# Two-layer transformer with convolutional and differential attention and routed experts

A Trainium2 kernel in raw Bass, and a series of changes to it. Each change is traced through the code, then its result is given.

Layer 0 mixes tokens by grouped attention and a 31-tap convolution, layer 1 by differential attention, and each layer ends in a router and 32 experts whose rows are gathered in blocks of 64. SP streams weights, PE multiplies and transposes into eight PSUM banks, ACT and DVE evacuate and compute, and Pool does rope products, convolution adds and the indirect gathers. Mixer buffers, `hTf` and the three-slot expert weight ring reuse the same SBUF bytes at different times, placed by `Region.take` at fixed offsets. Every order between engines, and between a DMA and an engine, comes from explicit semaphore counts. Pool also zero-fills the last 1,024 rows of each `y_dram` and signals that on `s_y0`, 16 per fill.

## The inputs

The reference program's inputs, by name, type and shape:

~~~text
x: float32 [1, 512, 1024]
norm_mix: float32 [2, 1024]
norm_ffn: float32 [2, 1024]
norm_final: float32 [1024]
ev_w_in: float32 [1, 1024, 1792]
ev_q_norm: float32 [1, 64]
ev_k_norm: float32 [1, 64]
ev_conv_w: float32 [1, 31, 512]
ev_conv_b: float32 [1, 512]
ev_gn_g: float32 [1, 512]
ev_gn_b: float32 [1, 512]
ev_w_out: float32 [1, 1024, 1024]
od_w_in: float32 [1, 1024, 3072]
od_lam_q1: float32 [1, 64]
od_lam_k1: float32 [1, 64]
od_lam_q2: float32 [1, 64]
od_lam_k2: float32 [1, 64]
od_subln: float32 [1, 128]
od_w_out: float32 [1, 1024, 1024]
rel_bias: float32 [32, 8]
moe_w_group: float32 [2, 1024, 4]
moe_b_group: float32 [2, 4]
moe_w_expert: float32 [2, 1024, 32]
moe_b_expert: float32 [2, 32]
moe_w1: float32 [2, 32, 1024, 512]
moe_w3: float32 [2, 32, 1024, 512]
moe_w2: float32 [2, 32, 512, 1024]
~~~

## The kernel

This version passes the check below. Parts that the changes do not touch are left out, as marked.

~~~python
import math
P = 128
T, D = 512, 1024
TT, KD = T // P, D // P
DEPTH = 2
HD = 64
A_HEADS, A_KV = 8, 2
A_HEADS_PER_KV = A_HEADS // A_KV
CONV_W = 31
C_HEADS = 8
NG, NPG, NE = 4, 8, 32
FH = 512
FK = FH // P
HH = FH // 2
SLOT = 64
NBLK = NE + 2 * T // SLOT
RING = 3
LAM_INIT = 0.8 - 0.6 * math.exp(-0.3 * 1)
NB_L0, NB_L1 = 6, 8
REL = 1024
RB_W = T + 3 * P
C_COLS = {}
# ... lines 23 to 28 left out
C_W = _at
P_COLS = {}
# ... lines 31 to 36 left out
P_W = _at
def build(nc, x, consts, params, bucket, norm_final, ev_w_in, ev_w_out, od_w_in, od_w_out, w1, w3, w2, out):
# ... lines 39 to 43 left out
    ALU, ACT, AX = mybir.AluOpType, mybir.ActivationFunctionType, mybir.AxisListType.X
    ctx = ExitStack()
    with ctx:
# ... lines 47 to 49 left out
            def __init__(self, at, size):
                self.at, self.end = at, at + size
            def take(self, name, shape, dt=F32):
                n = size_of[dt]
                for s in shape[1:]:
                    n *= s
                n = (n + 31) // 32 * 32
                t = nc.alloc_sbuf_tensor_at(name, shape, dt, offset=self.at)
                self.at += n
                assert self.at <= self.end, name
                return t
        KB = 1024
        ctx.enter_context(nc.sbuf_tensor("arena", [P, (nc.sbuf_usable_end - base) // 4 - 64], F32))
# ... lines 63 to 69 left out
        X = keep.take("X", [P, TT, D])
        CT = keep.take("CT", [P, C_W])
        PR = keep.take("PR", [P, P_W])
# ... lines 73 to 75 left out
        def cst(name):
            a, w = C_COLS[name]
            return CT[:, a:a + w]
        def par(name):
            a, w = P_COLS[name]
            return PR[:, a:a + w]
        rows = Region(rows_at, 16 * KB)
        HN = rows.take("HN", [P, TT, D])
        PT = Region(rows_at, 16 * KB).take("PT", [P, 2, TT, T])
# ... lines 85 to 100 left out
        YG = Region(ring_at + 96 * KB, 32 * KB).take("YG", [P, 2 * TT, D])
        gfin = Region(ring_at, 4 * KB).take("gfin", [P, D])
        m0 = Region(ring_at + 32 * KB, 112 * KB)
        hi0, lo0 = m0.take("hi0", [P, KD, T], F32R), m0.take("lo0", [P, KD, T], F32R)
        raw0 = m0.take("raw0", [P, 2, 4, 512])
        whi0, wlo0 = m0.take("whi0", [P, 4, 512], F32R), m0.take("wlo0", [P, 4, 512], F32R)
        zqk = m0.take("zqk", [P, TT, 640])
        v0 = m0.take("v0", [P, TT, P])
        sg0 = m0.take("sg0", [P, 4, T])
        hpad = m0.take("hpad", [P, 4, T + CONV_W - 1])
        kvT = sg0[:, 0:2, :]
        ctmp = Region(ring_at + 96 * KB, 8 * KB).take("ctmp", [P, 4, T])
        qT0 = m0.take("qT0", [P, 4, T])
        kz0 = m0.take("kz0", [P, A_KV, 2, T])
        m1 = Region(ring_at, 144 * KB)
        raw1 = m1.take("raw1", [P, 2, 4, 512])
        whi1, wlo1 = m1.take("whi1", [P, 4, 512], F32R), m1.take("wlo1", [P, 4, 512], F32R)
        hi1, lo1 = m1.take("hi1", [P, KD, T], F32R), m1.take("lo1", [P, KD, T], F32R)
        qT1 = m1.take("qT1", [P, 8, T])
        kT1 = m1.take("kT1", [P, 8, T])
        v1 = m1.take("v1", [P, TT, D])
        kz1 = m1.take("kz1", [P, 2, 2, T])
        Wb = m1.take("Wb", [P, 2, RB_W])
# ... lines 124 to 135 left out
        slotsel = tl.take("slotsel", [P, 8, SLOT])
        blksel = tl.take("blksel", [P, 8, NBLK + 1])
        sm = Region(small_at, 8 * KB)
        mx = sm.take("mx", [P, 64])
# ... lines 140 to 145 left out
        sm = Region(small_at, 8 * KB)
        logT = sm.take("logT", [NG + NE, T])
        lg = sm.take("lg", [P, TT, NG + NE])
        g8 = sm.take("g8", [P, TT, 8])
        gm = sm.take("gm", [P, TT, 8])
        gi = sm.take("gi", [P, TT, 8], U32)
        em = sm.take("em", [P, TT, 8])
        ei = sm.take("ei", [P, TT, 8], U32)
        r4 = sm.take("r4", [P, 12, TT])
        ohg = sm.take("ohg", [P, TT, NG])
        elw = sm.take("elw", [P, TT, NG, NPG])
        elg = sm.take("elg", [P, TT, NPG])
        eid = sm.take("eid", [P, TT, 2])
        OH = sm.take("OH", [P, TT, 2, NE])
# ... lines 160 to 175 left out
        B = [ctx.enter_context(nc.psum_tensor(f"bank{i}", [P, 512], F32)) for i in range(8)]
        hn_dram = [nc.dram_tensor(f"hn_dram{l}", (T, D), F32, kind="Internal").ap() for l in range(DEPTH)]
        y_dram = [nc.dram_tensor(f"y_dram{l}", (NBLK * SLOT, D), F32, kind="Internal").ap() for l in range(DEPTH)]
        skew_dram = nc.dram_tensor("skew_dram", (8, P, REL), F32, kind="Internal").ap()
        def sem(name):
            return ctx.enter_context(nc.semaphore(name))
# ... lines 182 to 211 left out
        def sems2(name):
            return [sem(f"{name}_{l}") for l in range(DEPTH)]
# ... lines 214 to 231 left out
        FEATURE_MAJOR = {1, 2, 3, 6, 7, 8, 9}
        def stage(G):
            return (raw0, whi0, wlo0) if G < NB_L0 else (raw1, whi1, wlo1)
# ... lines 235 to 290 left out
        def swapped_halves(ap):
            return ap.rearrange("p (h two s) -> p h two s", two=2, s=16)
        def bcast(ap, n):
            return ap.unsqueeze(2).broadcast_to([ap.shape[0], ap.shape[1], n])
        conv_w = par("convw").rearrange("p (c w) -> p c w", c=4)
        DVE_CHUNKS = 2
# ... lines 297 to 299 left out
        def load_bias(eng, h):
            src = bass.AP(skew_dram.tensor, h * P * REL + P - 1, [[REL - 1, P], [1, RB_W]])
            eng.dma_start(Wb[:, h % 2, :], src).then_inc(s_wb[h % 2], 16)
        @block.sync
        def _(sp):
# ... lines 305 to 309 left out
            sp.wait_ge(s_line, 2)
            sp.dma_start(skew_dram, line[:, :].unsqueeze(1).broadcast_to([8, P, REL])).then_inc(s_line_st, 16)
            load_group(sp, 1)
            def load_w13(l, s, e):
                src = slice(e, e + 1) if isinstance(e, int) else bass.ds(e, 1)
                for j, w in enumerate((w1, w3)):
                    sp.dma_start(W13[s][:, j, :, :], w[l, src].rearrange("e (k p) f -> p (e k) f", p=P)
                                 ).then_inc(s_w13[l][s], 16)
            def load_w2(l, s, e):
                src = slice(e, e + 1) if isinstance(e, int) else bass.ds(e, 1)
                sp.dma_start(W2[s][:, :, :], w2[l, src].rearrange("e (k p) d -> p (e k) d", p=P)
                             ).then_inc(s_w2[l][s], 16)
            for l in range(DEPTH):
                if l == 0:
                    for G in (2, 3, 4, 5):
                        load_group(sp, G)
                        if G == 3:
                            load_w13(0, 0, 0)
                else:
                    tot = sp.snap(sp.value_load(blkI[0:1, NE:NE + 1], min_val=NE, max_val=NBLK))
                    sp.wait_ge(s_g2[0], tot)
                    for G in range(NB_L0, NB_L0 + NB_L1 - 1):
# ... lines 332 to 335 left out
                            for h in range(2):
                                load_bias(sp, h)
                    for h in range(2, C_HEADS):
                        sp.wait_ge(s_mx[1], 8 * (h - 1))
                        load_bias(sp, h)
                    load_group(sp, NB_L0 + NB_L1 - 1)
                sp.wait_ge(s_gdone, 4 * (NB_L0 if l == 0 else NB_L0 + NB_L1))
                if l == 1:
                    load_w13(1, 0, 0)
                load_w2(l, 0, 0)
                load_w13(l, 1, 1)
                sp.wait_ge(s_hnst, 16 * l + 16)
                load_w2(l, 1, 1)
                load_w13(l, 2, 2)
                sp.wait_ge(s_lgps, l + 1)
                sp.wait_ge(s_xg[l], 16)
                load_w2(l, 2, 2)
                sp.wait_ge(s_bst, 2 * l + 2)
                def refill(s, e):
                    done = sp.snap(sp.value_load(blkI[0:1, slice(e - 2, e - 1) if isinstance(e, int) else bass.ds(e - 2, 1)],
                                                 min_val=1, max_val=NBLK))
                    sp.wait_ge(s_g1[l], done * 2)
                    load_w13(l, s, e)
                    sp.wait_ge(s_g2[l], done)
                    load_w2(l, s, e)
# ... lines 361 to 363 left out
                for e in range(NE // RING * RING, NE):
                    refill(e % RING, e)
            tot = sp.snap(sp.value_load(blkI[0:1, NE:NE + 1], min_val=NE, max_val=NBLK))
            sp.wait_ge(s_g2[1], tot)
            sp.dma_start(gfin[:, :], norm_final.rearrange("(a d) -> a d", a=1).broadcast_to([P, D])).then_inc(s_gfin, 16)
            sp.wait_ge(s_out, 16 * TT)
        @block.tensor
        def _(pe):
# ... lines 372 to 387 left out
            def mixer0():
                transposes(0)
                pe.wait_ge(s_lo, KD)
                def kv_transposes():
                    for j in range(2):
                        pe.wait_ge(s_kvT, j + 1)
                        for t in range(TT):
                            last = pe.transpose(B[6 + j][:, t * P:t * P + P], kvT[:, j, t * P:t * P + P], ident)
                        last.then_inc(s_kvtr, 1)
                for G in range(4):
                    dense(pe, G, hi0, lo0, {3: kv_transposes} if G == 2 else None)
                pe.wait_ge(s_gfree[0], 8)
                pe.wait_ge(s_gfree[1], 8)
# ... lines 401 to 406 left out
                N = A_HEADS * TT
# ... lines 408 to 451 left out
            def mixer1():
# ... lines 453 to 458 left out
                def mean_squares(h):
                    pe.wait_ge(s_osq, h + 1)
                    if h >= 1:
                        pe.wait_ge(s_ors, h)
                    pe.matmul(B[7][:, :], cst("mean128"), osq[:, :], start=True, stop=True).then_inc(s_ms, 1)
                N = C_HEADS * TT
# ... lines 465 to 495 left out
            def router(l):
                w = par("wr").rearrange("p (l k n) -> p l k n", l=DEPTH, k=KD)
                def logits(k):
                    pe.wait_ge(s_hfa if k % 2 else s_hfd, KD // 2 * l + k // 2 + 1)
                    return pe.matmul(B[0][0:NG + NE, :], w[:, l, k, :], hTf[:, k, :], start=k == 0, stop=k == KD - 1)
                transposes(2 * l + 1, {k: (lambda k=k: logits(k - 2)) for k in range(2, KD)})
                logits(KD - 2)
                logits(KD - 1).then_inc(s_lgps, 1)
                pe.wait_ge(s_lgT, l + 1)
                for t in range(TT):
                    last = pe.transpose(B[1][:, t * 64:t * 64 + NG + NE], logT[:, t * P:t * P + P], ident[0:NG + NE, 0:NG + NE])
                last.then_inc(s_lgtr, 1)
                pe.wait_ge(s_M, l + 1)
                pe.wait_ge(s_cbf, 3)
                for t in range(TT):
                    for u in range(t + 1):
                        last = pe.matmul(B[2][:, t * NE:t * NE + NE], cbf[:, 0 if u == t else 1, :], Mb[:, u, :],
                                         start=u == 0, stop=u == t)
                last.then_inc(s_rank, 1)
                for t in range(TT):
                    last = pe.matmul(B[3][0:NE, 0:1], Mb[:, t, :], cbf[:, 1, 0:1], start=t == 0, stop=t == TT - 1)
                last.then_inc(s_cnt, 1)
                pe.wait_ge(s_nb, l + 1)
                pe.matmul(B[4][:, 0:NE + 1], nbb[:, :], cbf[0:NE, 2, 0:NE + 1], start=True, stop=True).then_inc(s_cnt, 1)
                pe.wait_ge(s_sel, l + 1)
                for j in range(8):
                    last = pe.matmul(B[5][0:SLOT, 0:NBLK + 1], slotsel[:, j, :], blksel[:, j, :], start=j == 0, stop=j == 7)
                last.then_inc(s_idx, 1)
            def experts(l):
                pe.wait_ge(s_tabs, l + 1)
                def row_transposes():
                    pe.transpose(B[0][:, 0:P], xg2[:, 0:P], ident)
                    for k in range(1, KD):
                        last = pe.transpose(B[0][:, k * SLOT:k * SLOT + SLOT], xg[:, k * P:k * P + P], ident[0:SLOT, 0:SLOT])
                    return last
                def hidden_transposes(c):
                    bank = B[(2, 5)[c]]
                    pe.transpose(bank[:, 0:P], hh2[:, 2 * c * P:2 * c * P + P], ident)
                    return pe.transpose(bank[:, SLOT:2 * SLOT], hh[:, (2 * c + 1) * P:(2 * c + 2) * P], ident[0:SLOT, 0:SLOT])
                def expert(e, s, use):
# ... lines 536 to 538 left out
                    with pe.Fori(b0, b1) as b:
# ... lines 540 to 547 left out
                        for c in range(2):
                            pe.wait_ge(s_h[l], 2 * b + c + 1)
                            hidden_transposes(c).then_inc(s_htr[l], 1)
                            if c == 0:
                                pe.wait_ge(s_xg[l], 16 * b + 32)
                                row_transposes().then_inc(s_xtr[l], 1)
                                pe.wait_ge(s_w2[l][s], 16 * use)
# ... lines 555 to 560 left out
                        last.then_inc(s_g2[l], 1)
                pe.wait_ge(s_xg[l], 16)
                row_transposes().then_inc(s_xtr[l], 1)
                with pe.Fori(0, NE // RING) as i:
# ... lines 565 to 574 left out
        def _(act):
# ... lines 576 to 581 left out
            def rms(i, ready):
                act.activation(tabw[:, 0:1], cst("eps6"), ACT.Ln)
                for t in range(TT):
                    act.wait_ge(*ready(t))
                    act.activation(HN[:, t, :], X[:, t, :], ACT.Square, accum_out=stats[:, t:t + 1]).then_inc(s_sq, 1)
                act.wait_ge(s_sq, (TT + 1) * i + TT)
                act.activation(stats[:, 4:8], stats[:, 0:4], ACT.Ln, scale=1.0 / D, bias=cst("eps6")).then_inc(s_sq, 1)
                act.wait_ge(s_sq, (TT + 1) * (i + 1))
                act.activation(stats[:, 8:12], stats[:, 4:8], ACT.Exp, scale=-0.5).then_inc(s_rstd, 1)
            def mixer_input(i, l, hi):
                for k in range(KD):
                    act.wait_ge(s_htps, KD * i + k + 1)
                    act.activation(hi[:, k, :], B[k][:, :], ACT.Copy, scale=par("nmix")[:, l * KD + k:l * KD + k + 1]
                                   ).then_inc(s_hi, 1)
            def splits(G, middle=None, second=None, ks=range(KD)):
                for k in ks:
                    split_hi(act, G, k)
                    if k == 1 and second:
                        second()
                    if k == 3 and middle:
                        middle()
            def evacuate(G, write):
                for a in range(4):
                    act.wait_ge(s_gdone, 4 * G + a + 1)
                    write(a, B[4 * (G % 2) + a]).then_inc(s_gfree[G % 2], 1)
            def mixer0():
# ... lines 608 to 611 left out
                def kv():
                    for a in range(2):
                        act.wait_ge(s_gdone, 4 + 2 * a + 2)
                        act.activation(kvT[:, a, :], B[4 + a][:, :], ACT.Copy).then_inc(s_kvT, 1)
                splits(2, kv)
                act.wait_ge(s_gfree[0], 4)
                act.wait_ge(s_gfree[1], 4)
                act.activation(ropetmp[:, :, :], zqk[:, :, :], ACT.Square).then_inc(s_zsq, 1)
                def head_rstd():
                    act.wait_ge(s_zss, 1)
                    act.activation(ssq[:, :], ssq[:, :], ACT.Ln, scale=1.0 / HD, bias=cst("eps6")).then_inc(s_zsq, 1)
                    act.wait_ge(s_zsq, 2)
                    act.activation(ssq[:, :], ssq[:, :], ACT.Exp, scale=-0.5).then_inc(s_zrs, 1)
                splits(3, lambda: evacuate(2, lambda a, b: act.activation(sg0[:, a, :], b[:, :], ACT.Sigmoid)), head_rstd)
                for j in range(4):
                    if j == 0:
                        act.wait_ge(s_y0, 32)
                    act.wait_ge(s_qktr, j + 1)
                    act.activation(qT0[:, j, :], B[j][:, :], ACT.Copy).then_inc(s_qk, 1)
                act.wait_ge(s_qktr, 5)
                act.wait_ge(s_gfree[1], 8)
                def product(i):
                    w, c = pool_taps[i]
                    if i >= 6:
                        act.wait_ge(s_cadd, i - 5)
                    if w == 0:
                        ins = act.activation(sg0[:, c, :], hpad[:, c, 0:T], ACT.Identity, scale=conv_w[:, c, 0:1], bias=par("convb")[:, c:c + 1])
                    else:
                        ins = act.activation(ctmp[:, i % 4, :], hpad[:, c, w:w + T], ACT.Copy, scale=conv_w[:, c, w:w + 1])
                    ins.then_inc(s_cprod, 1)
                N = A_HEADS * TT
# ... lines 643 to 682 left out
            def mixer1():
# ... lines 684 to 686 left out
                for G in range(7, 12):
                    if G == 7:
                        def mid():
                            evacuate(6, lambda a, b: act.activation(qT1[:, a, :], b[:, :], ACT.Copy, scale=HD ** -0.5))
                    elif G == 9:
                        def mid():
                            evacuate(8, lambda a, b: act.activation(kT1[:, a, :], b[:, :], ACT.Copy))
                    elif G == 11:
                        def mid():
                            evacuate(10, lambda a, b: act.activation(v1[:, a, 0:512], b[:, :], ACT.Copy))
                    else:
                        mid = None
                    splits(G, mid)
                N = C_HEADS * TT
# ... lines 701 to 738 left out
                    if n >= 16 and n % (2 * TT) == 0:
                        for h in range((n - 16) // TT, (n - 16) // TT + 2):
                            act.wait_ge(s_on, h + 1)
                            act.activation(hi1[:, h, :], osb[:, h % 3, :], ACT.Copy, scale=lamt[:, 7:8]).then_inc(s_cathi[1], 1)
                splits(12, ks=range(4, KD))
                splits(13)
            def router(l):
                i = 2 * l + 1
                rms(i, lambda t: (s_mix[l], t + 1 + TT))
                for k in range(1, KD, 2):
                    act.wait_ge(s_htps, KD * i + k + 1)
                    act.activation(hTf[:, k, :], B[k][:, :], ACT.Copy, scale=par("nffn")[:, l * KD + k:l * KD + k + 1]).then_inc(s_hfa, 1)
                act.wait_ge(s_lgps, l + 1)
                act.activation(logT[:, :], B[0][0:NG + NE, :], ACT.Copy).then_inc(s_lgT, 1)
                act.wait_ge(s_rt, 2 * l + 1)
                act.activation(r4[:, 8:12, :].rearrange("p a b -> p (a b)"), g8[:, :, 0:4], ACT.Exp).then_inc(s_gexp, 1)
                act.wait_ge(s_rt, 2 * l + 2)
                act.activation(r4[:, 5, :], r4[:, 4, :], ACT.Exp).then_inc(s_gexp, 1)
            def experts(l):
                act.wait_ge(s_bst, 2 * l + 2)
                tot = act.snap(act.value_load(blkI[0:1, NE:NE + 1], min_val=NE, max_val=NBLK))
                act.activation(r4[:, 11, :], r4[:, 4, :], ACT.Copy).then_inc(s_yev[l], 1)
                act.activation(r4[:, 10, :], r4[:, 4, :], ACT.Copy).then_inc(s_yst[l], 1)
                y = y_dram[l].rearrange("(b s) d -> b s d", s=SLOT)
                with act.Fori(0, tot) as b:
                    for c in range(2):
# ... lines 765 to 774 left out
                    for j in range(2):
                        act.dma_start(y[bass.ds(b, 1), :, j * 512:j * 512 + 512].rearrange("b s n -> (b s) n"),
                                      ysb[j * SLOT:j * SLOT + SLOT, :]).then_inc(s_yst[l], 16)
            for l in range(DEPTH):
                (mixer0, mixer1)[l]()
                router(l)
# ... lines 781 to 786 left out
        def _(dve):
            dve.wait_ge(s_const, 32)
            lp = par("lam").rearrange("p (j d) -> p j d", j=4)
            for j in range(2):
                dve.tensor_tensor_reduce(out=(ssum, rsum)[j][:, :], in0=lp[:, 2 * j, :], in1=lp[:, 2 * j + 1, :], scale=1.0, scalar=0.0,
                                         op0=ALU.mult, op1=ALU.add, accum_out=lamt[:, j:j + 1]).then_inc(s_lam, 1)
            dve.wait_ge(s_lam, 3)
            dve.tensor_tensor(lamt[:, 4:5], lamt[:, 2:3], lamt[:, 3:4], ALU.subtract).then_inc(s_lam, 1)
            dve.wait_ge(s_lam, 4)
            dve.tensor_scalar(lamt[:, 5:6], lamt[:, 4:5], LAM_INIT, None, ALU.add).then_inc(s_lam, 1)
            dve.tensor_scalar(lamt[:, 7:8], par("subln"), 1.0 - LAM_INIT, None, ALU.mult).then_inc(s_lam, 1)
            for j, name in enumerate(("tri", "ones", "triexp")):
                w = C_COLS[name][1]
                dve.tensor_copy(cbf[:, j, 0:w], cst(name)).then_inc(s_cbf, 1)
            def normalise(i):
                dve.wait_ge(s_rstd, i + 1)
                for t in range(TT):
                    dve.tensor_scalar(HN[:, t, :], X[:, t, :], stats[:, 8 + t:9 + t], None, ALU.mult).then_inc(s_hn, 1)
            def mixer_input(i, l, hi, lo):
                for k in range(KD):
                    dve.wait_ge(s_hi, KD * (i // 2) + k + 1)
                    dve.scalar_tensor_tensor(out=lo[:, k, :], in0=B[k][:, :], scalar=par("nmix")[:, l * KD + k:l * KD + k + 1],
                                             in1=hi[:, k, :].bitcast(F32), op0=ALU.mult, op1=ALU.subtract).then_inc(s_lo, 1)
            def splits(G, middle=None, then=None, ks=range(KD)):
                for k in ks:
                    split_lo(dve, G, k)
                    if k == 3 and middle:
                        middle()
                    if then and k in then:
                        then[k]()
            def evacuate(G, write, signal=True):
                for a in range(4):
                    dve.wait_ge(s_gdone, 4 * G + a + 1)
                    write(a, B[4 * (G % 2) + a]).then_inc(s_gfree[G % 2], 1)
            def add_residual(l, half):
                G = (4, 12)[l] + half
                def write(a, b):
                    return dve.tensor_tensor(X[:, a, half * 512:half * 512 + 512], b[:, :], X[:, a, half * 512:half * 512 + 512], ALU.add)
# ... lines 825 to 827 left out
            def mixer0():
# ... lines 829 to 833 left out
                def conv(n):
                    for _ in range(n):
# ... lines 836 to 845 left out
                        else:
                            ins = dve.scalar_tensor_tensor(out=sg0[:, c, :], in0=hpad[:, c, w:w + T], scalar=conv_w[:, c, w:w + 1],
                                                           in1=sg0[:, c, :], op0=ALU.mult, op1=ALU.add)
                        ins.then_inc(s_conv if w < CONV_W - 1 else s_convd, 1)
                        taps_done[0] += 1
                splits(2)
# ... lines 852 to 854 left out
                def head_squares():
                    dve.wait_ge(s_zsq, 1)
                    dve.tensor_reduce(ssq[:, :], ropetmp[:, :, :].rearrange("p t (h d) -> p (t h) d", d=HD), AX, ALU.add).then_inc(s_zss, 1)
                def head_scale():
                    dve.wait_ge(s_zrs, 1)
                    z3 = zqk[:, :, :].rearrange("p t (h d) -> p (t h) d", d=HD)
                    dve.tensor_tensor(z3, z3, bcast(ssq[:, :], HD), ALU.mult).then_inc(s_zn, 1)
# ... lines 862 to 869 left out
                dve.wait_ge(s_zn, 9)
                dve.tensor_tensor(zqk[:, :, :], zqk[:, :, :], ropetmp[:, :, :], ALU.add).then_inc(s_rope, 1)
                dve.wait_ge(s_gfree[0], 8)
                dve.wait_ge(s_zero0, 2)
                evacuate(3, lambda a, b: dve.tensor_tensor(hpad[:, a, 15:15 + T], b[:, :], sg0[:, a, :], ALU.mult))
                dve.wait_ge(s_qktr, 5)
                dve.wait_ge(s_zero0, 1)
                for kv_ in range(A_KV):
                    for o in range(2):
                        dve.tensor_copy(kz0[o * HD:o * HD + HD, kv_, o, :], B[4][kv_ * HD:kv_ * HD + HD, :]).then_inc(s_qk, 1)
                N = A_HEADS * TT
                def normalise_p(m):
                    dve.wait_ge(s_exp[0], m + 1)
                    dve.reciprocal(rsum[:, m:m + 1], ssum[:, m:m + 1]).then_inc(s_rs[0], 1)
                    dve.wait_ge(s_rs[0], m + 1)
                    dve.tensor_scalar(P0[:, m % 3, :], P0[:, m % 3, :], rsum[:, m:m + 1], None, ALU.mult).then_inc(s_pn[0], 1)
                def cat_lo(j):
                    dve.wait_ge(s_cathi[0], j + 1)
                    dve.tensor_tensor(lo0[:, j, :], B[4 + j % 2][:, :], hi0[:, j, :].bitcast(F32), ALU.subtract).then_inc(s_cat[0], 1)
                for n in range(N):
                    dve.wait_ge(s_s[0], n + 1)
                    dve.reduce_max(mx[:, n:n + 1], B[n % 2][:, :], AX).then_inc(s_mx[0], 1)
                    dve.wait_ge(s_mx[0], n + 1)
                    dve.tensor_scalar(nmx[:, n:n + 1], mx[:, n:n + 1], -HD ** -0.5, None, ALU.mult).then_inc(s_nmx[0], 1)
# ... lines 894 to 915 left out
            def mixer1():
# ... lines 917 to 925 left out
                N = C_HEADS * TT
# ... lines 927 to 939 left out
                def head_norm(h):
                    dve.wait_ge(s_orms, h // 2 + 1)
                    dve.tensor_tensor(osb[:, h % 3, :], osb[:, h % 3, :], msum[:, h % 2, :], ALU.mult).then_inc(s_on, 1)
                def head_lo(h):
                    dve.wait_ge(s_cathi[1], h + 1)
                    dve.scalar_tensor_tensor(out=lo1[:, h, :], in0=osb[:, h % 3, :], scalar=lamt[:, 7:8], in1=hi1[:, h, :].bitcast(F32),
                                             op0=ALU.mult, op1=ALU.subtract).then_inc(s_cat[1], 1)
# ... lines 947 to 953 left out
                for n in range(N):
# ... lines 955 to 957 left out
                    for m in range(2):
# ... lines 959 to 962 left out
                        dve.tensor_tensor_reduce(out=Pm[:, n % 2, m, :], in0=B[2 * m + n % 2][:, :], in1=Wb[:, h % 2, o:o + T],
                                                 scale=1.0, scalar=-3.0e38, op0=ALU.add, op1=ALU.max,
                                                 accum_out=mx[:, 2 * n + m:2 * n + m + 1]).then_inc(s_mx[1], 1)
                    dve.wait_ge(s_mx[1], 2 * n + 2)
# ... lines 967 to 973 left out
                        splits(12, ks=range(4))
                    heads(n)
                splits(12, ks=range(4, KD))
                splits(13)
                add_residual(1, 0)
                add_residual(1, 1)
            def router(l):
                i = 2 * l + 1
                normalise(i)
                for k in range(0, KD, 2):
                    dve.wait_ge(s_htps, KD * i + k + 1)
                    dve.tensor_scalar(hTf[:, k, :], B[k][:, :], par("nffn")[:, l * KD + k:l * KD + k + 1], None, ALU.mult
                                      ).then_inc(s_hfd, 1)
                step = [0]
                s_v = s_mv[l]
                def count(ins):
                    step[0] += 1
                    ins.then_inc(s_v, 1)
                def link(ins):
                    step[0] += 1
                    ins.then_inc(s_v, 1)
                    dve.wait_ge(s_v, step[0])
                link(dve.memset(g8[:, :, :], -3.0e38))
                dve.wait_ge(s_lgtr, l + 1)
                lgp = B[1][:, 0:TT * 64].rearrange("p (t n) -> p t n", t=TT)[:, :, 0:NG + NE]
                br = par("br").rearrange("p (l n) -> p l n", l=DEPTH)[:, l, :].unsqueeze(1).broadcast_to([P, TT, NG + NE])
                link(dve.tensor_tensor(lg[:, :, :], lgp, br, ALU.add))
                link(dve.tensor_copy(g8[:, :, 0:NG], lg[:, :, 0:NG]))
                for t in range(TT):
                    (link if t == TT - 1 else count)(dve.max(gm[:, t, :], g8[:, t, :]))
                for t in range(TT):
                    (link if t == TT - 1 else count)(dve.max_index(gi[:, t, :], gm[:, t, :], g8[:, t, :]))
                gf = r4[:, 0, :]
                link(dve.tensor_copy(gf, gi[:, :, 0]))
                dve.tensor_tensor(g8[:, :, 0:NG], lg[:, :, 0:NG], gm[:, :, 0:1].broadcast_to([P, TT, NG]), ALU.subtract
                                  ).then_inc(s_rt, 1)
                it = cst("iota")
                link(dve.tensor_tensor(ohg[:, :, :], it[:, 0:NG].unsqueeze(1).broadcast_to([P, TT, NG]), bcast(gf, NG), ALU.is_equal))
                for t in range(TT):
                    (link if t == TT - 1 else count)(dve.tensor_tensor(elw[:, t, :, :], lg[:, t, NG:NG + NE].rearrange("p (g e) -> p g e", g=NG),
                                           bcast(ohg[:, t, :], NPG), ALU.mult))
                for t in range(TT):
                    (link if t == TT - 1 else count)(dve.tensor_reduce(elg[:, t, :], elw[:, t, :, :].rearrange("p g e -> p e g"), AX, ALU.add))
                for t in range(TT):
                    (link if t == TT - 1 else count)(dve.max(em[:, t, :], elg[:, t, :]))
                for t in range(TT):
                    (link if t == TT - 1 else count)(dve.max_index(ei[:, t, :], em[:, t, :], elg[:, t, :]))
                link(dve.tensor_copy(eid[:, :, :], ei[:, :, 0:2]))
                dve.tensor_tensor(r4[:, 4, :], em[:, :, 1], em[:, :, 0], ALU.subtract).then_inc(s_rt, 1)
                link(dve.scalar_tensor_tensor(out=eid[:, :, :], in0=bcast(gf, 2), scalar=float(NPG), in1=eid[:, :, :],
                                              op0=ALU.mult, op1=ALU.add))
                for j in range(2):
                    (link if j else count)(dve.tensor_tensor(OH[:, :, j, :], it[:, 0:NE].unsqueeze(1).broadcast_to([P, TT, NE]),
                                           bcast(eid[:, :, j], NE), ALU.is_equal))
                dve.tensor_tensor(Mb[:, :, :], OH[:, :, 0, :], OH[:, :, 1, :], ALU.add).then_inc(s_M, 1)
                dve.wait_ge(s_gexp, 2 * l + 1)
                link(dve.tensor_reduce(r4[:, 1, :], r4[:, 8:12, :].rearrange("p a b -> p (a b)").rearrange("p (t g) -> p t g", t=TT), AX, ALU.add))
                link(dve.reciprocal(r4[:, 2, :], r4[:, 1, :]))
                dve.wait_ge(s_gexp, 2 * l + 2)
                link(dve.tensor_scalar(r4[:, 6, :], r4[:, 5, :], 1.0, None, ALU.add))
                link(dve.reciprocal(r4[:, 7, :], r4[:, 6, :]))
                link(dve.tensor_tensor(wgt[:, :, 0], r4[:, 7, :], r4[:, 2, :], ALU.mult))
# ... lines 1036 to 1038 left out
                for j in range(2):
                    (link if j else count)(dve.tensor_tensor(pk[:, :, j, :], OH[:, :, j, :], rp, ALU.mult))
                link(dve.tensor_reduce(rk[:, 0, :], pk[:, :, :, :].rearrange("p t j e -> p (t j) e"), AX, ALU.add))
                dve.wait_ge(s_cnt, 2 * l + 1)
                link(dve.tensor_copy(nbk[:, 0:1], B[3][0:NE, 0:1]))
                link(dve.tensor_tensor(nbk[:, 1:8], nbk[:, 0:1].broadcast_to([NE, 7]), cst("thr")[0:NE, :], ALU.is_gt))
                link(dve.tensor_reduce(nbk[:, 8:9], nbk[:, 1:8], AX, ALU.add))
                link(dve.tensor_scalar(nbk[:, 9:10], nbk[:, 8:9], 1.0, None, ALU.add))
                dve.tensor_copy(nbb[:, :], nbk[:, 9:10].broadcast_to([NE, P])).then_inc(s_nb, 1)
                dve.wait_ge(s_cnt, 2 * l + 2)
                dve.tensor_copy(blkI[:, :], B[4][0:1, 0:NE + 1]).then_inc(s_bst, 1)
                dve.tensor_copy(blkf[:, :], B[4][:, 0:NE + 1]).then_inc(s_bst, 1)
                dve.wait_ge(s_bst, 2 * l + 2)
                link(dve.tensor_tensor(thrm[:, :, :], bcast(rk[:, 0, :], 7), cst("thr").unsqueeze(1).broadcast_to([P, 8, 7]), ALU.is_ge))
                link(dve.tensor_reduce(rk[:, 1, :], thrm[:, :, :], AX, ALU.add))
                bs = blkf[:, 0:NE].unsqueeze(1).broadcast_to([P, 8, NE])
                link(dve.tensor_tensor(pk[:, :, :, :].rearrange("p t j e -> p (t j) e"), OH[:, :, :, :].rearrange("p t j e -> p (t j) e"), bs, ALU.mult))
                link(dve.tensor_reduce(rk[:, 2, :], pk[:, :, :, :].rearrange("p t j e -> p (t j) e"), AX, ALU.add))
                link(dve.tensor_tensor(rk[:, 3, :], rk[:, 2, :], rk[:, 1, :], ALU.add))
                link(dve.scalar_tensor_tensor(out=rk[:, 4, :], in0=rk[:, 1, :], scalar=-float(SLOT), in1=rk[:, 0, :],
                                              op0=ALU.mult, op1=ALU.add))
                link(dve.scalar_tensor_tensor(out=rk[:, 5, :], in0=rk[:, 3, :], scalar=float(SLOT), in1=rk[:, 4, :],
                                              op0=ALU.mult, op1=ALU.add))
                link(dve.tensor_copy(sloti[:, :], rk[:, 5, :]))
                dve.tensor_tensor(slotsel[:, :, :], it.unsqueeze(1).broadcast_to([P, 8, SLOT]), bcast(rk[:, 4, :], SLOT), ALU.is_equal)
                link(dve.tensor_tensor(blksel[:, :, :], it[:, 0:NBLK + 1].unsqueeze(1).broadcast_to([P, 8, NBLK + 1]), bcast(rk[:, 3, :], NBLK + 1), ALU.is_equal))
                for t in range(TT):
                    last = dve.tensor_scalar(blksel[:, 2 * t:2 * t + 2, :], blksel[:, 2 * t:2 * t + 2, :], cst("tok")[:, t:t + 1], None, ALU.mult)
                    if t < TT - 1:
                        count(last)
                last.then_inc(s_sel, 1)
                dve.wait_ge(s_idx, l + 1)
                dve.tensor_copy(idxI[:, :], B[5][0:SLOT, 0:NBLK + 1]).then_inc(s_tabs, 1)
                dve.wait_ge(s_hnst, 16 * l + 16)
                link(dve.memset(xg2[SLOT:P, 0:P], 0.0))
                link(dve.memset(hh2[SLOT:P, 0:P], 0.0))
                link(dve.memset(hh2[SLOT:P, 2 * P:3 * P], 0.0))
                dve.memset(r4[:, 3, :], 0.0).then_inc(s_xT[l], 1)
            def experts(l):
                tot = dve.snap(dve.value_load(blkI[0:1, NE:NE + 1], min_val=NE, max_val=NBLK))
                gain = bcast(par("nffn")[:, l * KD:l * KD + KD], SLOT)
                def rows():
                    dve.tensor_tensor(xT[:, :, :], B[0][:, :].rearrange("p (k s) -> p k s", k=KD), gain, ALU.mult).then_inc(s_xT[l], 1)
# ... lines 1082 to 1090 left out
            def combine(l):
                for t in range(TT):
                    for j in range(2):
# ... lines 1094 to 1096 left out
                        dve.scalar_tensor_tensor(out=X[:, t, :], in0=YG[:, 2 * t + j, :], scalar=wgt[:, t, j:j + 1], in1=X[:, t, :],
                                                 op0=ALU.mult, op1=ALU.add).then_inc(s_mo[l], 1)
            for l in range(DEPTH):
                (mixer0, mixer1)[l]()
                router(l)
                experts(l)
                combine(l)
            normalise(4)
            dve.wait_ge(s_gfin, 16)
            for t in range(TT):
                dve.wait_ge(s_hn, 4 * TT + t + 1)
                dve.tensor_tensor(HN[:, t, :], HN[:, t, :], gfin[:, :], ALU.mult).then_inc(s_hn, 1)
        @block.gpsimd
        def _(pool):
            pool.memset(kz0[:, :, :, :], 0.0).then_inc(s_zero0, 1)
            pool.memset(hpad[:, :, :], 0.0).then_inc(s_zero0, 1)
            pool.memset(qT0[:, :, :], 0.0).then_inc(s_zero0, 1)
            pool.wait_ge(s_zero0, 3)
            for l in range(DEPTH):
                pool.dma_start(y_dram[l][NE * SLOT:NBLK * SLOT, :].rearrange("(a p) d -> p a d", p=P),
                               qT0[:, 0:2, :].rearrange("p a t -> p (a t)").unsqueeze(1).broadcast_to([P, (NBLK - NE) * SLOT // P, D])
                               ).then_inc(s_y0, 16)
            pool.wait_ge(s_const, 32)
            for j, g in enumerate(("qn", "kn")):
                pool.tensor_tensor(gc[:, j, :, :], cst("ropec").rearrange("p (t d) -> p t d", t=TT),
                                   par(g).unsqueeze(1).broadcast_to([P, TT, HD]), ALU.mult).then_inc(s_tab, 1)
                sv = cst("ropes").rearrange("p (t h two s) -> p t h two s", t=TT, two=2, s=16)
                ov = gs[:, j, :, :].rearrange("p t (h two s) -> p t h two s", two=2, s=16)
                gv = swapped_halves(par(g))
                for o in range(2):
                    pool.tensor_tensor(ov[:, :, :, o, :], sv[:, :, :, o, :], gv[:, :, 1 - o, :].unsqueeze(1).broadcast_to([P, TT, 2, 16]),
                                       ALU.mult).then_inc(s_tab2, 1)
            pool.wait_ge(s_zn, 1)
            pool.wait_ge(s_tab2, 4)
            for t in range(TT):
                for j, (a, n) in enumerate(((0, A_HEADS), (A_HEADS, A_KV))):
                    src = zqk[:, t, a * HD:(a + n) * HD].rearrange("p (h g two s) -> p h g two s", g=2, two=2, s=16)
                    dst = ropetmp[:, t, a * HD:(a + n) * HD].rearrange("p (h g two s) -> p h g two s", g=2, two=2, s=16)
                    tab = gs[:, j, t, :].rearrange("p (g two s) -> p g two s", two=2, s=16)
                    for o in range(2):
                        last = pool.tensor_tensor(dst[:, :, :, o, :], src[:, :, :, 1 - o, :],
                                                  tab[:, :, o, :].unsqueeze(1).broadcast_to([P, n, 2, 16]), ALU.mult)
            last.then_inc(s_r2, 1)
            for i, (w, c) in enumerate(pool_taps):
                n_first = 4 - DVE_CHUNKS
                if w == 0:
                    continue
                pool.wait_ge(s_cprod, i + 1)
                if w >= 2:
                    pool.wait_ge(s_cadd, i - 2 * n_first + 1)
                last = w == CONV_W - 1
                pool.tensor_tensor(sg0[:, c, :], sg0[:, c, :], ctmp[:, i % 4, :], ALU.add).then_inc(s_convp if last else s_cadd, 1)
            def experts(l):
                pool.wait_ge(s_hn, (2 * l + 2) * TT)
                pool.dma_start(hn_dram[l].rearrange("(t p) d -> p t d", p=P), HN[:, :, :]).then_inc(s_hnst, 16)
                pool.wait_ge(s_tabs, l + 1)
                tot = pool.snap(pool.value_load(blkI[0:1, NE:NE + 1], min_val=NE, max_val=NBLK))
                pool.wait_ge(s_hnst, 16 * l + 16)
                more = pool.snap(tot + 1)
                with pool.Fori(0, more) as b:
# ... lines 1157 to 1160 left out
                    pool.indirect_dma_start(out=xg2[0:SLOT, :], out_offset=None, in_=hn_dram[l],
                                            in_offset=bass.IndirectOffsetOnAxis(ap=icol[:, :], axis=0)).then_inc(s_xg[l], 16)
                pool.wait_ge(s_yst[l], 32 * tot + 1)
                pool.tensor_tensor(icol2[:, :], CT[:, 0:1], CT[:, 0:1], ALU.mult).then_inc(s_all, 1)
                pool.wait_ge(s_all, l + 1)
                pool.wait_ge(s_y0, 32)
                for j in range(2 * TT):
                    pool.indirect_dma_start(out=YG[:, j, :], out_offset=None, in_=y_dram[l],
                                            in_offset=bass.IndirectOffsetOnAxis(ap=sloti[:, j:j + 1], axis=0)).then_inc(s_yg[j], 16)
            experts(0)
# ... lines 1171 to 1181 left out
def shape_constants():
    import numpy as np
    c = np.zeros((P, C_W), np.float32)
    def put(name, value):
        a, w = C_COLS[name]
        c[:, a:a + w] = value
# ... lines 1188 to 1201 left out
    ang = np.concatenate([np.tile((tok // 64)[:, None] * inv, 2), np.tile((tok % 64)[:, None] * inv, 2)], axis=1)
    sign = np.tile(np.repeat([-1.0, 1.0], 16), 2)
# ... lines 1204 to 1215 left out
    def put(name, value, rows=P):
        a, w = P_COLS[name]
        pr[:rows, a:a + w] = value
# ... lines 1219 to 1232 left out
def kernel(**inputs):
# ... lines 1234 to 1244 left out
    args = [nc.dram_tensor(n, a.shape, mybir.dt.from_np(a.dtype), kind="ExternalInput").ap() for n, a in arrays.items()]
    args.append(nc.dram_tensor("out_dram", (1, T, D), mybir.dt.float32, kind="ExternalOutput").ap())
# ... lines 1247 to 1250 left out
~~~

## The check

Each version is built for the chip and then run in the instruction-level simulator with its race detector on. The run must end, and the outputs must be finite and agree with the reference within bounds. A version can fail by a data race (a PSUM bank conflict among them), a semaphore race, a deadlock, NaN or inf, wrong values, a read of memory that it has not written, or a refusal by the build. The simulator fills memory that was never written with NaN and refuses most reads of bytes that still belong to an earlier tile.

## Change 1, to the kernel above

~~~diff
--- before.py
+++ after.py
@@ -111,6 +111,7 @@
         kvT = sg0[:, 0:2, :]
         ctmp = Region(ring_at + 96 * KB, 8 * KB).take("ctmp", [P, 4, T])
         qT0 = m0.take("qT0", [P, 4, T])
+        zeros = m0.take("zeros", [P, T])
         kz0 = m0.take("kz0", [P, A_KV, 2, T])
         m1 = Region(ring_at, 144 * KB)
         raw1 = m1.take("raw1", [P, 2, 4, 512])
@@ -342,13 +343,15 @@
                 sp.wait_ge(s_gdone, 4 * (NB_L0 if l == 0 else NB_L0 + NB_L1))
                 if l == 1:
                     load_w13(1, 0, 0)
+                if l == 0:
+                    sp.wait_ge(s_y0, 32)
                 load_w2(l, 0, 0)
                 load_w13(l, 1, 1)
                 sp.wait_ge(s_hnst, 16 * l + 16)
                 load_w2(l, 1, 1)
+                sp.wait_ge(s_xg[l], 16)
                 load_w13(l, 2, 2)
                 sp.wait_ge(s_lgps, l + 1)
-                sp.wait_ge(s_xg[l], 16)
                 load_w2(l, 2, 2)
                 sp.wait_ge(s_bst, 2 * l + 2)
                 def refill(s, e):
@@ -624,8 +627,6 @@
                     act.activation(ssq[:, :], ssq[:, :], ACT.Exp, scale=-0.5).then_inc(s_zrs, 1)
                 splits(3, lambda: evacuate(2, lambda a, b: act.activation(sg0[:, a, :], b[:, :], ACT.Sigmoid)), head_rstd)
                 for j in range(4):
-                    if j == 0:
-                        act.wait_ge(s_y0, 32)
                     act.wait_ge(s_qktr, j + 1)
                     act.activation(qT0[:, j, :], B[j][:, :], ACT.Copy).then_inc(s_qk, 1)
                 act.wait_ge(s_qktr, 5)
@@ -745,6 +746,7 @@
             def router(l):
                 i = 2 * l + 1
                 rms(i, lambda t: (s_mix[l], t + 1 + TT))
+                act.wait_ge(s_y0, 32)
                 for k in range(1, KD, 2):
                     act.wait_ge(s_htps, KD * i + k + 1)
                     act.activation(hTf[:, k, :], B[k][:, :], ACT.Copy, scale=par("nffn")[:, l * KD + k:l * KD + k + 1]).then_inc(s_hfa, 1)
@@ -980,6 +982,7 @@
             def router(l):
                 i = 2 * l + 1
                 normalise(i)
+                dve.wait_ge(s_y0, 32)
                 for k in range(0, KD, 2):
                     dve.wait_ge(s_htps, KD * i + k + 1)
                     dve.tensor_scalar(hTf[:, k, :], B[k][:, :], par("nffn")[:, l * KD + k:l * KD + k + 1], None, ALU.mult
@@ -1065,7 +1068,7 @@
                 for t in range(TT):
                     last = dve.tensor_scalar(blksel[:, 2 * t:2 * t + 2, :], blksel[:, 2 * t:2 * t + 2, :], cst("tok")[:, t:t + 1], None, ALU.mult)
                     if t < TT - 1:
-                        count(last)
+                        link(last)
                 last.then_inc(s_sel, 1)
                 dve.wait_ge(s_idx, l + 1)
                 dve.tensor_copy(idxI[:, :], B[5][0:SLOT, 0:NBLK + 1]).then_inc(s_tabs, 1)
~~~

The change reserves an unused `zeros` tile ahead of `kz0`, moves the `s_y0` wait from before ACT's `qT0` copies to SP and both router halves, takes the `s_xg[l]` wait earlier, and links the `blksel` scalings. Two things are to be checked: whether the `y_dram` fills have finished reading `qT0` before ACT overwrites it, and whether the `s_mv` count still matches `step`.

Pool still issues two fills whose source is `qT0[:, 0:2, :]`; the new `zeros` is neither written nor read. Each fill raises `s_y0` by 16 when it completes. ACT writes the same bytes with `act.activation(qT0[:, j, :], B[j][:, :], ACT.Copy)` for j = 0 and 1, and the one wait left in that loop is now `act.wait_ge(s_qktr, j + 1)`, which counts transposes into `B[j]`. ACT's `act.wait_ge(s_y0, 32)` stands in `router`, and ACT runs `mixer0` first. SP's wait holds back SP's own later loads, none of which this copy waits for. Pool having issued the fills earlier proves nothing: the Trainium skill's page "DMA: Bandwidth & Descriptors" makes the full completion increment the sign that a transfer is done. The write to `qT0` at j = 0 is therefore unordered against the fills' reads.

In the `blksel` loop, t = 0, 1, 2 go through `link`, which adds one to `step[0]` and one increment to `s_v`, the same amounts that `count` adds. The fourth raises `s_sel` alone, so that count matches. The race on `qT0` remains, and query values can enter the tail in place of zeros.

Verdict: it fails with a data race.

Result: the version failed with a data race.

~~~text
RaceCondition: Single-core race (core 0)
WRITE(qT0_83) without proper synchronization with prior op READ(qT0_83) that updates s_y0 to 32, but this WRITE only waited on s_y0 >= 0. The prior op is SDMA packets on SWDGE queue 0 (qPoolDynamic) engines 0,1,2,3,4,5,6,7,8,9,10,11,12,13,14,15 (#1 on engine 0).
Prior Instruction I-7047 :  PL DMACopy out=[dt.float32@y_dram1_set+2097152:[[1024, 128], [131072, 8], [1, 1024]]] in=[dt.float32@qT0_83_set:[[2048, 128], [0, 8], [1, 1024]]] queue=qPoolDynamic mode=Copy oob_is_err=True cce_op=AluOpType.bypass single_packet=False ant_dge_precooked=False  update:S[s_y0]+=16
Current Instruction I-4189 : ACT Activation wait:S[s_qktr]>=1 out=[dt.float32@qT0_83_set:[[2048, 128], [1, 512]]] in=[dt.float32@bank0_set:[[512, 128], [1, 512]], 0, 1, 0] func=ActivationFunctionType.Copy  update:S[s_qk]++1
~~~

## Change 2, to the kernel above

~~~diff
--- before.py
+++ after.py
@@ -111,6 +111,7 @@
         kvT = sg0[:, 0:2, :]
         ctmp = Region(ring_at + 96 * KB, 8 * KB).take("ctmp", [P, 4, T])
         qT0 = m0.take("qT0", [P, 4, T])
+        zeros = m0.take("zeros", [P, T])
         kz0 = m0.take("kz0", [P, A_KV, 2, T])
         m1 = Region(ring_at, 144 * KB)
         raw1 = m1.take("raw1", [P, 2, 4, 512])
@@ -346,9 +347,9 @@
                 load_w13(l, 1, 1)
                 sp.wait_ge(s_hnst, 16 * l + 16)
                 load_w2(l, 1, 1)
+                sp.wait_ge(s_xg[l], 16)
                 load_w13(l, 2, 2)
                 sp.wait_ge(s_lgps, l + 1)
-                sp.wait_ge(s_xg[l], 16)
                 load_w2(l, 2, 2)
                 sp.wait_ge(s_bst, 2 * l + 2)
                 def refill(s, e):
@@ -624,8 +625,6 @@
                     act.activation(ssq[:, :], ssq[:, :], ACT.Exp, scale=-0.5).then_inc(s_zrs, 1)
                 splits(3, lambda: evacuate(2, lambda a, b: act.activation(sg0[:, a, :], b[:, :], ACT.Sigmoid)), head_rstd)
                 for j in range(4):
-                    if j == 0:
-                        act.wait_ge(s_y0, 32)
                     act.wait_ge(s_qktr, j + 1)
                     act.activation(qT0[:, j, :], B[j][:, :], ACT.Copy).then_inc(s_qk, 1)
                 act.wait_ge(s_qktr, 5)
@@ -745,6 +744,7 @@
             def router(l):
                 i = 2 * l + 1
                 rms(i, lambda t: (s_mix[l], t + 1 + TT))
+                act.wait_ge(s_y0, 32)
                 for k in range(1, KD, 2):
                     act.wait_ge(s_htps, KD * i + k + 1)
                     act.activation(hTf[:, k, :], B[k][:, :], ACT.Copy, scale=par("nffn")[:, l * KD + k:l * KD + k + 1]).then_inc(s_hfa, 1)
@@ -980,6 +980,7 @@
             def router(l):
                 i = 2 * l + 1
                 normalise(i)
+                dve.wait_ge(s_y0, 32)
                 for k in range(0, KD, 2):
                     dve.wait_ge(s_htps, KD * i + k + 1)
                     dve.tensor_scalar(hTf[:, k, :], B[k][:, :], par("nffn")[:, l * KD + k:l * KD + k + 1], None, ALU.mult
@@ -1110,12 +1111,7 @@
         def _(pool):
             pool.memset(kz0[:, :, :, :], 0.0).then_inc(s_zero0, 1)
             pool.memset(hpad[:, :, :], 0.0).then_inc(s_zero0, 1)
-            pool.memset(qT0[:, :, :], 0.0).then_inc(s_zero0, 1)
-            pool.wait_ge(s_zero0, 3)
-            for l in range(DEPTH):
-                pool.dma_start(y_dram[l][NE * SLOT:NBLK * SLOT, :].rearrange("(a p) d -> p a d", p=P),
-                               qT0[:, 0:2, :].rearrange("p a t -> p (a t)").unsqueeze(1).broadcast_to([P, (NBLK - NE) * SLOT // P, D])
-                               ).then_inc(s_y0, 16)
+            pool.memset(zeros[:, :], 0.0).then_inc(s_zero0, 1)
             pool.wait_ge(s_const, 32)
             for j, g in enumerate(("qn", "kn")):
                 pool.tensor_tensor(gc[:, j, :, :], cst("ropec").rearrange("p (t d) -> p t d", t=TT),
@@ -1137,6 +1133,10 @@
                         last = pool.tensor_tensor(dst[:, :, :, o, :], src[:, :, :, 1 - o, :],
                                                   tab[:, :, o, :].unsqueeze(1).broadcast_to([P, n, 2, 16]), ALU.mult)
             last.then_inc(s_r2, 1)
+            pool.wait_ge(s_zero0, 3)
+            for l in range(DEPTH):
+                pool.dma_start(y_dram[l][NE * SLOT:NBLK * SLOT, :].rearrange("(p a) (h n) -> p (a h) n", p=P, n=T),
+                               zeros[:, :].unsqueeze(1).broadcast_to([P, (NBLK - NE) * SLOT // P * D // T, T])).then_inc(s_y0, 16)
             for i, (w, c) in enumerate(pool_taps):
                 n_first = 4 - DVE_CHUNKS
                 if w == 0:
~~~

The change fills the `y_dram` tail from a new `zeros` tile, issues those DMAs after the rope products, moves the `s_y0` waits to the routers, and takes the `s_xg[l]` wait earlier. Two things are to be checked: whether the new `y_dram` view and the `zeros` broadcast cover every tail row, and whether the fills finish reading `zeros` before any later write lands on its bytes.

`NBLK` is 32 + 2 * 512 / 64 = 48, so each tail has 16 * 64 = 1,024 rows of 1,024 values. `(p a) (h n) -> p (a h) n` with p = 128 and n = 512 gives a = 8, h = 2 and a view of [128, 16, 512]. The broadcast count is 1024 // 128 * 1024 // 512 = 16. Each tail element is named once, and Pool waits for the third `s_zero0` increment, the memset of `zeros`.

`take` places `zeros` behind `qT0`, so ACT's copies, which write all four planes of `qT0`, miss the fills' source. The 2,048 bytes start 135,648 bytes past `ring_at`, in the last 16 KB of the 144 KB ring; slots 0 and 1, 48 KB each, end at 96 KB. ACT and DVE both wait for `s_y0` at 2 * 16 before any `hTf` write. SP's slot 2 loads follow `sp.wait_ge(s_xg[l], 16)`; that gather follows `s_tabs`, which DVE raises after its own `s_y0` wait. ACT's later stores into `y` also follow its wait, so reads and fills are finished first.

Verdict: it passes the check.

Result: the version passed the check.

## Change 3, on top of change 2

~~~diff
--- before.py
+++ after.py
@@ -343,6 +343,8 @@
                 sp.wait_ge(s_gdone, 4 * (NB_L0 if l == 0 else NB_L0 + NB_L1))
                 if l == 1:
                     load_w13(1, 0, 0)
+                if l == 0:
+                    sp.wait_ge(s_y0, 32)
                 load_w2(l, 0, 0)
                 load_w13(l, 1, 1)
                 sp.wait_ge(s_hnst, 16 * l + 16)
@@ -980,7 +982,6 @@
             def router(l):
                 i = 2 * l + 1
                 normalise(i)
-                dve.wait_ge(s_y0, 32)
                 for k in range(0, KD, 2):
                     dve.wait_ge(s_htps, KD * i + k + 1)
                     dve.tensor_scalar(hTf[:, k, :], B[k][:, :], par("nffn")[:, l * KD + k:l * KD + k + 1], None, ALU.mult
~~~

The change adds a layer-0 wait on `s_y0` in SP before `load_w2(l, 0, 0)` and removes the one that DVE makes in `router` before its `hTf` writes. Two things are to be checked: whether DVE's even-`k` writes to `hTf` remain ordered after the `y_dram` fills' reads of `zeros`, and whether SP's new wait can be met without anything that SP issues later.

DVE now goes from `normalise(i)` straight to `dve.wait_ge(s_htps, KD * i + k + 1)`. `normalise` waits for `s_rstd`, which ACT raises in `rms`, ahead of ACT's `act.wait_ge(s_y0, 32)`. For layer 0, i = 1, and plane k = 2 needs 8 + 2 + 1 = 11. In PE's dictionary the call at k = 2 is `logits(0)`, which needs DVE's `s_hfd`; the first to need ACT's `s_hfa` is `logits(1)` at k = 3, so ACT's wait does not reach this write.

`zeros` covers bytes 135,648 to 137,696 past `ring_at`. `hTf` lies in the ring's last 16 KB, which is why `load_w2(l, 2, 2)` waits for `s_lgps`; its plane 2 covers 135,168 to 137,216. The planes overlap, and DVE can write while a fill still reads.

SP's wait stands behind `s_gdone` at 24. Pool issues both fills during mixer 0, and the layer-0 loads after the wait serve only the experts, so SP proceeds. Its wait raises nothing that DVE reads before `hTf`: the write to `hTf` races with the read of `zeros`.

Verdict: it fails with a data race.

Result: the version failed with a data race.

~~~text
RaceCondition: Single-core race (core 0)
WRITE(hTf_70) without proper synchronization with prior op READ(zeros_84) that updates s_y0 to 32, but this WRITE only waited on s_y0 >= 0. The prior op is SDMA packets on SWDGE queue 0 (qPoolDynamic) engines 0,1,2,3,4,5,6,7,8,9,10,11,12,13,14,15 (#1 on engine 0).
Prior Instruction I-7064 :  PL DMACopy out=[dt.float32@y_dram1_set+2097152:[[512, 2048], [1, 1], [1, 512]]] in=[dt.float32@zeros_84_set:[[512, 128], [0, 16], [1, 512]]] queue=qPoolDynamic mode=Copy oob_is_err=True cce_op=AluOpType.bypass single_packet=False ant_dge_precooked=False  update:S[s_y0]+=16
[cut]
~~~

## Change 4, on top of change 2

~~~diff
--- before.py
+++ after.py
@@ -343,6 +343,8 @@
                 sp.wait_ge(s_gdone, 4 * (NB_L0 if l == 0 else NB_L0 + NB_L1))
                 if l == 1:
                     load_w13(1, 0, 0)
+                if l == 0:
+                    sp.wait_ge(s_y0, 32)
                 load_w2(l, 0, 0)
                 load_w13(l, 1, 1)
                 sp.wait_ge(s_hnst, 16 * l + 16)
@@ -744,7 +746,6 @@
             def router(l):
                 i = 2 * l + 1
                 rms(i, lambda t: (s_mix[l], t + 1 + TT))
-                act.wait_ge(s_y0, 32)
                 for k in range(1, KD, 2):
                     act.wait_ge(s_htps, KD * i + k + 1)
                     act.activation(hTf[:, k, :], B[k][:, :], ACT.Copy, scale=par("nffn")[:, l * KD + k:l * KD + k + 1]).then_inc(s_hfa, 1)
@@ -980,7 +981,6 @@
             def router(l):
                 i = 2 * l + 1
                 normalise(i)
-                dve.wait_ge(s_y0, 32)
                 for k in range(0, KD, 2):
                     dve.wait_ge(s_htps, KD * i + k + 1)
                     dve.tensor_scalar(hTf[:, k, :], B[k][:, :], par("nffn")[:, l * KD + k:l * KD + k + 1], None, ALU.mult
~~~

The change adds a layer-0 wait on `s_y0` in SP before `load_w2(l, 0, 0)` and removes the waits that ACT and DVE make in `router` before writing `hTf`. Two things are to be checked: whether SP's new wait can be met without anything that SP issues later, and whether every `hTf` write sharing bytes with `zeros` is ordered after the fills that read it.

SP reaches the new wait after `s_gdone` counts 4 * 6 = 24 for mixer groups that it loaded earlier. Pool's two fills give 2 * 16 = 32, and Pool issues them after its rope products, which wait on `s_zn` and on its own `s_tab2`, and after a further wait on its own `s_zero0`. The next SP load, `load_w2(l, 0, 0)`, serves only `expert`. The wait can be met.

`zeros` covers bytes 135,648 to 137,696 past `ring_at`. `hTf` lies in the ring's last 16 KB, with planes of 2,048 bytes, so DVE's plane 2 begins at 135,168 and ACT's plane 3 at 137,216; both share bytes with `zeros`. DVE's plane 2 waits for `s_htps` at 8 + 2 + 1 = 11, a count of PE transposes. `normalise` adds `s_rstd`, which ACT raises in `rms` with no `s_y0` wait ahead of it. SP's wait leads to the semaphores of its later loads, which neither engine's layer-0 `hTf` write waits for.

So DVE's write to `hTf` is unordered against the fills' reads of `zeros`. ACT's plane 3, at count 12, has the same fault and comes later. The version races.

Verdict: it fails with a data race.

Result: the version failed with a data race.

~~~text
RaceCondition: Single-core race (core 0)
WRITE(hTf_70) without proper synchronization with prior op READ(zeros_84) that updates s_y0 to 32, but this WRITE only waited on s_y0 >= 0. The prior op is SDMA packets on SWDGE queue 0 (qPoolDynamic) engines 0,1,2,3,4,5,6,7,8,9,10,11,12,13,14,15 (#1 on engine 0).
Prior Instruction I-7062 :  PL DMACopy out=[dt.float32@y_dram1_set+2097152:[[512, 2048], [1, 1], [1, 512]]] in=[dt.float32@zeros_84_set:[[512, 128], [0, 16], [1, 512]]] queue=qPoolDynamic mode=Copy oob_is_err=True cce_op=AluOpType.bypass single_packet=False ant_dge_precooked=False  update:S[s_y0]+=16
[cut]
~~~

## Change 5, on top of change 2

~~~diff
--- before.py
+++ after.py
@@ -343,6 +343,8 @@
                 sp.wait_ge(s_gdone, 4 * (NB_L0 if l == 0 else NB_L0 + NB_L1))
                 if l == 1:
                     load_w13(1, 0, 0)
+                if l == 0:
+                    sp.wait_ge(s_y0, 32)
                 load_w2(l, 0, 0)
                 load_w13(l, 1, 1)
                 sp.wait_ge(s_hnst, 16 * l + 16)
@@ -1001,9 +1003,8 @@
                 link(dve.tensor_tensor(lg[:, :, :], lgp, br, ALU.add))
                 link(dve.tensor_copy(g8[:, :, 0:NG], lg[:, :, 0:NG]))
                 for t in range(TT):
-                    (link if t == TT - 1 else count)(dve.max(gm[:, t, :], g8[:, t, :]))
-                for t in range(TT):
-                    (link if t == TT - 1 else count)(dve.max_index(gi[:, t, :], gm[:, t, :], g8[:, t, :]))
+                    link(dve.max(gm[:, t, :], g8[:, t, :]))
+                    link(dve.max_index(gi[:, t, :], gm[:, t, :], g8[:, t, :]))
                 gf = r4[:, 0, :]
                 link(dve.tensor_copy(gf, gi[:, :, 0]))
                 dve.tensor_tensor(g8[:, :, 0:NG], lg[:, :, 0:NG], gm[:, :, 0:1].broadcast_to([P, TT, NG]), ALU.subtract
@@ -1011,14 +1012,13 @@
                 it = cst("iota")
                 link(dve.tensor_tensor(ohg[:, :, :], it[:, 0:NG].unsqueeze(1).broadcast_to([P, TT, NG]), bcast(gf, NG), ALU.is_equal))
                 for t in range(TT):
-                    (link if t == TT - 1 else count)(dve.tensor_tensor(elw[:, t, :, :], lg[:, t, NG:NG + NE].rearrange("p (g e) -> p g e", g=NG),
+                    link(dve.tensor_tensor(elw[:, t, :, :], lg[:, t, NG:NG + NE].rearrange("p (g e) -> p g e", g=NG),
                                            bcast(ohg[:, t, :], NPG), ALU.mult))
                 for t in range(TT):
-                    (link if t == TT - 1 else count)(dve.tensor_reduce(elg[:, t, :], elw[:, t, :, :].rearrange("p g e -> p e g"), AX, ALU.add))
+                    link(dve.tensor_reduce(elg[:, t, :], elw[:, t, :, :].rearrange("p g e -> p e g"), AX, ALU.add))
                 for t in range(TT):
-                    (link if t == TT - 1 else count)(dve.max(em[:, t, :], elg[:, t, :]))
-                for t in range(TT):
-                    (link if t == TT - 1 else count)(dve.max_index(ei[:, t, :], em[:, t, :], elg[:, t, :]))
+                    link(dve.max(em[:, t, :], elg[:, t, :]))
+                    link(dve.max_index(ei[:, t, :], em[:, t, :], elg[:, t, :]))
                 link(dve.tensor_copy(eid[:, :, :], ei[:, :, 0:2]))
                 dve.tensor_tensor(r4[:, 4, :], em[:, :, 1], em[:, :, 0], ALU.subtract).then_inc(s_rt, 1)
                 link(dve.scalar_tensor_tensor(out=eid[:, :, :], in0=bcast(gf, 2), scalar=float(NPG), in1=eid[:, :, :],
~~~

The change adds a layer-0 `s_y0` wait in SP before `load_w2(l, 0, 0)`, pairs each `max` with its `max_index` in DVE's `router`, and makes those steps and the `elw` and `elg` steps `link`. Two things are to be checked: whether `step` equals the increments of `s_mv[l]` at every `link`, and whether SP's new wait can be met without anything SP issues later.

`link` adds one to `step[0]`, puts one increment of `s_v` on its instruction and waits for that total; `count` does the first two. `s_v` is `s_mv[l]`, one per layer, and `step` starts at 0 in each call. The memset, `lg` and `g8` links make 3. Four `max` and four `max_index` make 11, `gf` 12, `ohg` 13, four `elw` 17, four `elg` 21, and the `em`/`ei` pairs 29. The instructions carrying `s_rt` touch neither number. Each `max_index` reads the `gm[:, t, :]` or `em[:, t, :]` of the linked `max` before it, so the counts and the data both hold.

SP's wait stands behind `s_gdone` at 24, for six groups already loaded. Two fills supply 32. Before them Pool waits on `s_const`, which DVE's first line also needs, on `s_zn` from DVE's mixer 0, and on `s_tab2` at 4 and `s_zero0` at 3, which Pool raises itself. The next load, `load_w2(l, 0, 0)`, serves only `expert`. The wait clears, and ACT and DVE keep their `s_y0` waits ahead of `hTf`.

Verdict: it passes the check.

Result: the version passed the check.

## Change 6, to the kernel above

~~~diff
--- before.py
+++ after.py
@@ -111,6 +111,7 @@
         kvT = sg0[:, 0:2, :]
         ctmp = Region(ring_at + 96 * KB, 8 * KB).take("ctmp", [P, 4, T])
         qT0 = m0.take("qT0", [P, 4, T])
+        zeros = m0.take("zeros", [P, T])
         kz0 = m0.take("kz0", [P, A_KV, 2, T])
         m1 = Region(ring_at, 144 * KB)
         raw1 = m1.take("raw1", [P, 2, 4, 512])
@@ -342,13 +343,15 @@
                 sp.wait_ge(s_gdone, 4 * (NB_L0 if l == 0 else NB_L0 + NB_L1))
                 if l == 1:
                     load_w13(1, 0, 0)
+                if l == 0:
+                    sp.wait_ge(s_y0, 32)
                 load_w2(l, 0, 0)
                 load_w13(l, 1, 1)
                 sp.wait_ge(s_hnst, 16 * l + 16)
                 load_w2(l, 1, 1)
+                sp.wait_ge(s_xg[l], 16)
                 load_w13(l, 2, 2)
                 sp.wait_ge(s_lgps, l + 1)
-                sp.wait_ge(s_xg[l], 16)
                 load_w2(l, 2, 2)
                 sp.wait_ge(s_bst, 2 * l + 2)
                 def refill(s, e):
@@ -624,8 +627,6 @@
                     act.activation(ssq[:, :], ssq[:, :], ACT.Exp, scale=-0.5).then_inc(s_zrs, 1)
                 splits(3, lambda: evacuate(2, lambda a, b: act.activation(sg0[:, a, :], b[:, :], ACT.Sigmoid)), head_rstd)
                 for j in range(4):
-                    if j == 0:
-                        act.wait_ge(s_y0, 32)
                     act.wait_ge(s_qktr, j + 1)
                     act.activation(qT0[:, j, :], B[j][:, :], ACT.Copy).then_inc(s_qk, 1)
                 act.wait_ge(s_qktr, 5)
@@ -745,6 +746,7 @@
             def router(l):
                 i = 2 * l + 1
                 rms(i, lambda t: (s_mix[l], t + 1 + TT))
+                act.wait_ge(s_y0, 32)
                 for k in range(1, KD, 2):
                     act.wait_ge(s_htps, KD * i + k + 1)
                     act.activation(hTf[:, k, :], B[k][:, :], ACT.Copy, scale=par("nffn")[:, l * KD + k:l * KD + k + 1]).then_inc(s_hfa, 1)
@@ -980,6 +982,7 @@
             def router(l):
                 i = 2 * l + 1
                 normalise(i)
+                dve.wait_ge(s_y0, 32)
                 for k in range(0, KD, 2):
                     dve.wait_ge(s_htps, KD * i + k + 1)
                     dve.tensor_scalar(hTf[:, k, :], B[k][:, :], par("nffn")[:, l * KD + k:l * KD + k + 1], None, ALU.mult
~~~

The change reserves an unused `zeros` tile ahead of `kz0`, moves the `s_y0` wait from before ACT's `qT0` copies to SP and both router halves, and takes the `s_xg[l]` wait ahead of `load_w13(l, 2, 2)`. Two things are to be checked: whether the first gather can complete without that load, and whether the `y_dram` fills finish reading `qT0` before ACT overwrites it.

`load_w13(l, 2, 2)` raises only `s_w13[l][2]`, and its weights are for experts in slot 2. In `experts`, Pool's printed waits ahead of the gather loop are `s_hn`, `s_tabs` and `s_hnst`. DVE raises `s_hn` in `normalise` and `s_tabs` near the end of `router`, and the store of `HN` raises `s_hnst`. PE's `router` multiplies by `par("wr")`, and PE starts the experts only behind `pe.wait_ge(s_xg[l], 16)`. The first gather needs nothing from that load, so this place holds.

The fills still read `qT0[:, 0:2, :]`; `zeros` is not used. They raise `s_y0` by 16 each on completion. In `mixer0` the one wait left in ACT's loop that writes `qT0[:, j, :]` is `act.wait_ge(s_qktr, j + 1)`, a count of transposes into `B[j]`. ACT's wait on `s_y0` now comes in `router`, after all four copies, and the waits on SP and DVE gate none of them. Pool's issue order is not completion: the Trainium skill's page "DMA: Bandwidth & Descriptors" names the completion semaphore as the ordering an author has. The copy at j = 0 can overwrite `qT0` while a fill reads it, which is a data race.

Verdict: it fails with a data race.

Result: the version failed with a data race.

~~~text
RaceCondition: Single-core race (core 0)
WRITE(qT0_83) without proper synchronization with prior op READ(qT0_83) that updates s_y0 to 32, but this WRITE only waited on s_y0 >= 0. The prior op is SDMA packets on SWDGE queue 0 (qPoolDynamic) engines 0,1,2,3,4,5,6,7,8,9,10,11,12,13,14,15 (#1 on engine 0).
Prior Instruction I-7041 :  PL DMACopy out=[dt.float32@y_dram1_set+2097152:[[1024, 128], [131072, 8], [1, 1024]]] in=[dt.float32@qT0_83_set:[[2048, 128], [0, 8], [1, 1024]]] queue=qPoolDynamic mode=Copy oob_is_err=True cce_op=AluOpType.bypass single_packet=False ant_dge_precooked=False  update:S[s_y0]+=16
Current Instruction I-4189 : ACT Activation wait:S[s_qktr]>=1 out=[dt.float32@qT0_83_set:[[2048, 128], [1, 512]]] in=[dt.float32@bank0_set:[[512, 128], [1, 512]], 0, 1, 0] func=ActivationFunctionType.Copy  update:S[s_qk]++1
~~~
